# A change to a kernel

A Trainium2 kernel in Tile. Each change is traced through the code before it is run; then its result is given, and at the end why.

## The inputs

From the reference program:

~~~python
D_MODEL = 1024
BATCH = 1
SEQ = 256
DEPTH = 2
CTX_LEN = 256
GRID_W = 64
NORM_EPS = 1e-6
LRU_WIDTH = D_MODEL
LRU_BLOCKS = 16
LRU_BLOCK_W = LRU_WIDTH // LRU_BLOCKS
CONV_WIDTH = 4
RGLRU_C = 8.0
GLA_HEADS = 4
GLA_DK = D_MODEL // 2 // GLA_HEADS
GLA_DV = D_MODEL // GLA_HEADS
GLA_GATE_RANK = 16
GLA_TAU = 16.0
GLA_CHUNK = 64
ATT_HEADS = 8
ATT_KV_HEADS = 2
ATT_GROUP = ATT_HEADS // ATT_KV_HEADS
HEAD_DIM = 128
Q_BLOCK = 128
ROPE_THETA = 10000.0
ROPE_AXIS_DIM = HEAD_DIM // 2
D_FF = 4 * D_MODEL
N_BRANCHES = 3
BRANCH_WIDTH = D_MODEL
PROJ_WIDTHS = (LRU_WIDTH, LRU_WIDTH,
               GLA_HEADS * GLA_DK, GLA_HEADS * GLA_DK, GLA_HEADS * GLA_DV, GLA_HEADS * GLA_DV, 2 * GLA_GATE_RANK,
               ATT_HEADS * HEAD_DIM, ATT_KV_HEADS * HEAD_DIM, ATT_KV_HEADS * HEAD_DIM,
               N_BRANCHES * D_MODEL)
PROJ_SPLITS = tuple(sum(PROJ_WIDTHS[:i + 1]) for i in range(len(PROJ_WIDTHS) - 1))
D_PROJ = sum(PROJ_WIDTHS)
~~~

The reference program's inputs, by name, type and shape:

~~~text
x: float32 [1, 256, 1024]
c: float32 [1, 1024]
ctx: float32 [1, 256, 1024]
c_ctx: float32 [1024]
mod_w: float32 [2, 1024, 6144]
mod_b: float32 [2, 6144]
norm1_g: float32 [2, 1024]
norm2_g: float32 [2, 1024]
w_in: float32 [2, 1024, 9760]
conv_w: float32 [2, 4, 1024]
conv_b: float32 [2, 1024]
lru_a_w: float32 [2, 2, 16, 64, 64]
lru_a_b: float32 [2, 2, 1024]
lru_x_w: float32 [2, 2, 16, 64, 64]
lru_x_b: float32 [2, 2, 1024]
lru_lambda: float32 [2, 2, 1024]
gla_gate_w: float32 [2, 2, 16, 512]
gla_gate_b: float32 [2, 2, 512]
gla_norm_g: float32 [2, 256]
q_norm_g: float32 [2, 128]
k_norm_g: float32 [2, 128]
w_branch: float32 [2, 3, 1024, 1024]
w_out: float32 [2, 1024, 1024]
mlp_w1: float32 [2, 1024, 4096]
mlp_w2: float32 [2, 4096, 1024]
~~~

## The kernel

This version passes the check below.

~~~python
from contextlib import ExitStack
import concourse.bass as bass
import concourse.tile as tile
from concourse import mybir
from concourse._compat import with_exitstack
F32 = mybir.dt.float32
F32R = mybir.dt.float32r
U32 = mybir.dt.uint32
AF = mybir.ActivationFunctionType
ALU = mybir.AluOpType
PSUM = bass.MemoryType.PSUM
D = 1024
KT = 8
T = 512
EPS = 1e-6
NT2, NT1 = 10, 15
LYS0, LYS1 = (3, 2, 2, 1, 0), (3, 2, 2, 1, 0)
MG = (0, 0, 4, 8, 8), (0, 0, 4, 8, 8)
QORD = "q0mmfq1mmmfummm", "q0mmfq1mmmmmmf"
WSPB, EBB, G2B, WRB = 3, 1, 3, 3
NSPL = 5
WQ = 1
E_KC, E_QC, E_O, E_NEW, E_DEC, E_K, E_V, E_KT, E_PT = "V", "S", "S", "S", "G", "S", "S", "V", "V"
E_LYH, E_LXH, E_LXL = "S", "S", "V"
PMM = 4
NHP = 800
GZP, G0P = 2, 6
AHEAD = 800
L_SM, L_PT = 4.0, 1.5
M_A, M_S = 300, 2.0
NDVE = (0, 2, 5)
NL = 2
O_LX, O_LY, O_GQ, O_GK, O_GV, O_GR, O_GZ = 0, 1024, 2048, 2560, 3072, 4096, 5120
O_AQ, O_AK, O_AV, O_BG = 5152, 6176, 6432, 6688
PCOLS = {}
_n = 0
for _name, _w in (("n1", 8), ("n2", 8), ("modb", 48), ("cw", 32), ("cb", 8), ("ab", 16), ("xb", 16),
                  ("lam", 16), ("gb", 8), ("gng", 2), ("qg", 1), ("kg", 1)):
    PCOLS[_name] = (_n, _n + _w)
    _n += _w
NPAR = _n
def weight_order(l):
    o = []
    o += [("in", O_LY + 128 * i) for i in range(8)]
    o += [("in", O_LX + 128 * i) for i in range(8)]
    def head(h):
        return ([("in", O_GK + 128 * h), ("in", O_GQ + 128 * h)]
                + [("tok", O_GV + 256 * h, j) for j in range(4) if h % 2 == 0]
                + [("in", O_GR + 256 * h), ("in", O_GR + 256 * h + 128)])
    def merge(b, i):
        return [("br", b, i), ("in", O_BG + 1024 * b + 128 * i)]
    for h in range(2):
        o += head(h)
    for i in range(4):
        o += merge(0, i)
    o += head(2)
    for i in range(4, 8):
        o += merge(0, i)
    o += head(3)
    for c in (O_AK, O_AQ, O_AQ + 512):
        o += [("tok", c, j) for j in range(4)]
    for b in (1, 2):
        for i in range(8):
            o += merge(b, i)
    o += [("out", i) for i in range(8)]
    for c in range(5):
        if c < 4:
            o += [("w1", 8 * c + i) for i in range(8)]
        if c > 0:
            o += [("w2", c - 1, i) for i in range(8)]
    return o
class Tokens:
    def __init__(self, t, first):
        self.t, self.first = t, first
    def __getitem__(self, key):
        p, k, s = key
        return self.t[p, k, s.start - self.first:(T if s.stop is None else s.stop) - self.first]
@with_exitstack
def trunk_kernel(ctx: ExitStack, tc: tile.TileContext, out: bass.AP, d: dict):
    nc = tc.nc
    V, S, G, P = nc.vector, nc.scalar, nc.gpsimd, nc.tensor
    const = ctx.enter_context(tc.tile_pool(name="const", bufs=1))
    wraw = ctx.enter_context(tc.tile_pool(name="wraw", bufs=WRB))
    wsp = ctx.enter_context(tc.tile_pool(name="wsp", bufs=WSPB))
    hp = ctx.enter_context(tc.tile_pool(name="hp", bufs=1))
    yp = ctx.enter_context(tc.tile_pool(name="yp", bufs=2))
    bigp = ctx.enter_context(tc.tile_pool(name="bigp", bufs=1))
    lp = ctx.enter_context(tc.tile_pool(name="lp", bufs=1))
    t2 = ctx.enter_context(tc.tile_pool(name="t2", bufs=NT2))
    t1 = ctx.enter_context(tc.tile_pool(name="t1", bufs=NT1))
    g2 = ctx.enter_context(tc.tile_pool(name="g2", bufs=G2B))
    sm = ctx.enter_context(tc.tile_pool(name="sm", bufs=2))
    ps_mm = ctx.enter_context(tc.tile_pool(name="ps_mm", bufs=PMM, space=PSUM))
    ps_mx = ctx.enter_context(tc.tile_pool(name="ps_mx", bufs=8 - PMM, space=PSUM))
    def tmp():
        return t2.tile([128, 512], F32, name="t2")
    def gtmp():
        return g2.tile([128, 512], F32, name="g2")
    def tmp1(dt=F32, shape=(128, 256)):
        return t1.tile(list(shape), dt, name="t1")
    def rsqrt(dst, src, scale, eps):
        n = src.shape[-1]
        V.tensor_scalar(dst, src, scale, eps, op0=ALU.mult, op1=ALU.add)
        G.tensor_tensor(dst, dst, mhalf[:, :n], op=ALU.pow)
    def cp(e):
        return {"V": V.tensor_copy, "S": S.copy, "G": G.tensor_copy}[e]
    def mx():
        return ps_mx.tile([128, 512], F32, name="mx")
    ident = const.tile([128, 128], F32, name="ident")
    masks = const.tile([128, 2, 128], F32, name="masks")
    rmask = const.tile([128, 512], F32, name="rmask")
    par = const.tile([128, NL, NPAR], F32, name="par")
    cs = const.tile([128, KT, 32], F32, name="cs")
    ones = const.tile([128, 128], F32, name="ones")
    meanc = const.tile([128, 1], F32, name="meanc")
    epsc = const.tile([128, 1], F32, name="epsc")
    G.memset(cs, 0.0)
    c8 = const.tile([128, KT, 2], F32, name="c8")
    nc.sync.dma_start(c8, d["cs"])
    nc.sync.dma_start(ident, d["ident"])
    mhalf = const.tile([128, 16], F32, name="mhalf")
    G.memset(mhalf, -0.5)
    G.memset(ones, 1.0)
    G.memset(meanc, 1.0)
    G.memset(epsc, 1e-30)
    pick = const.tile([128, 2, 32], F32, name="pick")
    G.memset(pick, 0.0)
    for b in range(2):
        G.memset(pick[:, b, b:b + 1], 1.0)
    def pc(l, name, a=0, n=None):
        lo, hi = PCOLS[name]
        return par[:, l, lo + a:hi if n is None else lo + a + n]
    th = const.tile([128, KT, 2], F32, name="th")
    S.activation(th, c8, AF.Tanh, scale=0.5)
    V.scalar_tensor_tensor(th, th, 1.0, c8, op0=ALU.add, op1=ALU.mult)
    V.tensor_scalar(cs[:, :, 0:2], th, 0.5, None, op0=ALU.mult)
    def load_x():
        x = bigp.tile([128, KT, T], F32, name="big")
        for k in range(0, KT, 2):
            nc.sync.dma_start(x[:, k:k + 2, :], d["xt"][:, k:k + 2, :])
        return x
    x1 = load_x()
    nc.sync.dma_start(par, d["par"])
    order = {(l,) + w: i for i, (l, w) in enumerate((l, w) for l in range(NL) for w in weight_order(l))}
    def weight(*key, hi=None, lo=None, ahead=AHEAD):
        with tc.high_priority(ahead):
            r = wraw.tile([128, 1024], F32, name="wraw")
            nc.sync.dma_start(r, d["wt"][order[key]])
            wh = wsp.tile([128, 1024], F32R, name="wh")
            wl = wsp.tile([128, 1024], F32R, name="wl")
            if hi == "V":
                V.tensor_copy(wh, r)
            else:
                S.copy(wh, r)
            (G if lo == "G" else V).tensor_tensor(wl, r, wh.bitcast(F32), op=ALU.subtract)
        return wh, wl
    clock = [0.0]
    tasks = []
    busy = [False]
    def mm(o, a, b, **kw):
        clock[0] += b.shape[-1] * (4 if b.dtype == F32 else 1) / 2400
        P.matmul(o, a, b, **kw)
    def tp(o, a):
        clock[0] += a.shape[-1] * 2 / 2400
        P.transpose(o, a, ident)
    def step(t):
        busy[0] = True
        try:
            t[0] = clock[0] + next(t[1])
        except StopIteration:
            tasks.remove(t)
        busy[0] = False
    def tick():
        while not busy[0] and tasks:
            t = min(tasks, key=lambda t: t[0])
            if t[0] > clock[0]:
                break
            step(t)
    def spawn(gen):
        tasks.append([clock[0], gen])
    def finish(done=lambda: not tasks):
        while not done():
            t = min(tasks, key=lambda t: t[0])
            clock[0] = max(clock[0], t[0])
            step(t)
    done = set()
    def need(l, *us):
        finish(lambda: all((l, u) in done for u in us))
    def chain(*gens):
        for g in gens:
            yield from g
    def gemm(w, xh, xl, c0, c1=T):
        wh, wl = (a.rearrange("p (k m) -> p k m", k=8) for a in w)
        n = c1 - c0
        ps = ps_mm.tile([128, 512], F32, name="mm")
        for k in range(KT):
            a, b = xh[:, k, c0:c1], xl[:, k, c0:c1]
            tick()
            mm(ps[:, :n], wh[:, k, :], a, start=k == 0, stop=False)
            mm(ps[:, :n], wh[:, k, :], b, start=False, stop=False)
            mm(ps[:, :n], wl[:, k, :], a, start=False, stop=k == KT - 1)
        return ps[:, :n]
    def gemm_tok(l, c, hh, hl, ts):
        ps = {t: ps_mm.tile([128, 512], F32, name="mm") for t in ts}
        for j in range(4):
            wh, wl = (a.rearrange("p (k m) -> p k m", k=2) for a in weight(l, "tok", c, j))
            for t in ts:
                s = slice(128 * t, 128 * t + 128)
                for i in range(2):
                    k = 2 * j + i
                    tick()
                    mm(ps[t], hh[:, k, s], wh[:, i, :], start=k == 0, stop=False)
                    mm(ps[t], hh[:, k, s], wl[:, i, :], start=False, stop=False)
                    mm(ps[t], hl[:, k, s], wh[:, i, :], start=False, stop=k == KT - 1)
        return ps
    def split_to(hi, lo, src):
        S.copy(hi, src)
        V.tensor_tensor(lo, src, hi.bitcast(F32), op=ALU.subtract)
    modT = [lp.tile([128, 48, 2], F32, name=f"modT{l}") for l in range(NL)]
    def mod_cols(l, n, terms, nk, dsts):
        ps = mx()
        for k in range(nk):
            w, r = terms(k)
            for j in range(4):
                mm(ps[32 * j:32 * j + 32, :n], w, r(n * j), start=k == 0, stop=k == nk - 1)
        sb = tmp1()
        S.copy(sb[:, :n], ps[:, :n])
        yield 0.0
        pt = mx()
        m = n // 128
        for i in range(m):
            tp(pt[:, 128 * i:128 * i + 128], sb[:, 128 * i:128 * i + 128])
        src = pt[:, :n].rearrange("p (i j b) -> p j i b", i=m, j=4)[:, :, :, 0:2]
        q = 4 // len(dsts)
        for h, o in enumerate(dsts):
            dst = modT[l][:, o:o + q * m, :].rearrange("p (j i) b -> p j i b", j=q)
            bia = pc(l, "modb", o, q * m).rearrange("p (j i) -> p j i", j=q).unsqueeze(3).to_broadcast([128, q, m, 2])
            V.tensor_tensor(dst, src[:, q * h:q * h + q], bia, op=ALU.add)
    def mods(l, us, pace, nd=KT):
        halves = [(u, j) for u in us for j in range(2)]
        def load(u, j, k):
            with tc.high_priority(M_A):
                t = tmp()
                nc.sync.dma_start(t, d["mod_w"][l, u][:, k, 512 * j:512 * j + 512])
            return t
        def turn():
            if last:
                for _ in last[0]:
                    pass
                if last[2]:
                    done.add((l, last[1]))
        last = None
        for u, j in halves:
            bs = (0, 1) if l == 0 or u < 2 else (1,)
            acc = [tmp() for _ in bs]
            terms = [(pick[:, b, :], a) for a, b in zip(acc, bs)]
            nx = load(u, j, 0)
            for k in range(KT):
                t, nx = nx, load(u, j, k + 1) if k + 1 < KT else None
                if k >= nd:
                    terms.append((cs[:, k, :], t))
                    continue
                for a, b in zip(acc, bs):
                    c = cs[:, k, b:b + 1]
                    if k == 0:
                        S.activation(a, t, AF.Copy, scale=c)
                    else:
                        V.scalar_tensor_tensor(a, t, c, a, op0=ALU.mult, op1=ALU.add)
                yield pace
            yield M_S
            g = mod_cols(l, 128, lambda i, terms=terms: (terms[i][0], lambda c: terms[i][1][:, c:c + 128]),
                         len(terms), (4 * u if j == 0 else 8 + 4 * u,) if u < 2 else (8 * u + 4 * j,))
            next(g)
            turn()
            last = g, u, j
        yield pace
        turn()
    def mod_load(l, u, h, tag):
        t = yp.tile([128, KT, 2, 256], F32, name="modw", tag=tag)
        src = d["mod_w"][l, u]
        if u < 2:
            nc.sync.dma_start(t, src.rearrange("p k (h c) -> p k h c", h=2)[:, :, :, 256 * h:256 * h + 256])
        else:
            nc.sync.dma_start(t.rearrange("p k h c -> p k (h c)"), src[:, :, 512 * h:512 * h + 512])
        return t
    def mod_half(l, u, h, t):
        dsts = (4 * u + 2 * h, 8 + 4 * u + 2 * h) if u < 2 else (8 * u + 4 * h, 8 * u + 4 * h + 2)
        for _ in mod_cols(l, 128, lambda k: (cs[:, k, :], lambda c: t[:, k, c // 256, c % 256:c % 256 + 128]), KT,
                          dsts):
            pass
    def norm_stats(x, c0, c1=T):
        n = c1 - c0
        nt = n // 128
        acc = tmp()
        S.activation(acc[:, :n], x[:, 0, c0:c1], AF.Square)
        for k in range(1, KT):
            sq = tmp()
            S.activation(sq[:, :n], x[:, k, c0:c1], AF.Square)
            V.tensor_tensor(acc[:, :n], acc[:, :n], sq[:, :n], op=ALU.add)
        ps = mx()
        for t in range(nt):
            P.matmul(ps[:, t:t + 1], acc[:, 128 * t:128 * t + 128], meanc, start=True, stop=True)
        rs = sm.tile([128, 4], F32, name="rs")
        rsqrt(rs[:, :nt], ps[:, :nt], 1.0 / D, EPS)
        pb = mx()
        for t in range(nt):
            dg = tmp1()
            V.tensor_scalar(dg[:, :128], ident, rs[:, t:t + 1], None, op0=ALU.mult)
            P.matmul(pb[:, 128 * t:128 * t + 128], ones, dg[:, :128], start=True, stop=True)
        sb = tmp()
        S.copy(sb[:, :n], pb[:, :n])
        return pb, sb
    def norm_mul(l, which):
        a = sm.tile([128, 8, 2], F32, name="amul")
        g = pc(l, "n1" if which == 1 else "n2").unsqueeze(2).to_broadcast([128, 8, 2])
        return (hp.tile([128, KT, T], F32R, name="hh"), hp.tile([128, KT, T], F32R, name="hl"), a, g)
    def norm_apply(l, which, x, c0, c1, st, hn, ks):
        n = c1 - c0
        sh0, sc0 = (0, 8) if which == 1 else (24, 32)
        hh, hl, a, g = hn
        k0, k1, s0, s1 = ks[0], ks[-1] + 1, c0 // 256, c1 // 256
        V.scalar_tensor_tensor(a[:, k0:k1, s0:s1], modT[l][:, sc0 + k0:sc0 + k1, s0:s1], 1.0, g[:, k0:k1, s0:s1],
                               op0=ALU.add, op1=ALU.mult)
        for k in ks:
            h = tmp()
            if k % 2:
                G.tensor_tensor(h[:, :n], x[:, k, c0:c1], st[1][:, :n], op=ALU.mult)
            else:
                V.tensor_tensor(h[:, :n], x[:, k, c0:c1], st[0][:, :n], op=ALU.mult)
            for s in range(s0, s1):
                c = slice(256 * s - c0, 256 * s - c0 + 256)
                sc, sh = a[:, k, s:s + 1], modT[l][:, sh0 + k, s:s + 1]
                if k in NDVE:
                    V.tensor_scalar(h[:, c], h[:, c], sc, sh, op0=ALU.mult, op1=ALU.add)
                else:
                    S.activation(h[:, c], h[:, c], AF.Identity, scale=sc, bias=sh)
            split_to(hh[:, k, c0:c1], hl[:, k, c0:c1], h[:, :n])
    hn1 = norm_mul(0, 1)
    mq = [mod_load(0, q // 2, q % 2, ("yh", "yl")[q % 2]) for q in range(WQ)]
    first = [weight(0, "in", O_LY + 128 * i, hi="V", ahead=0) for i in range(2)]
    mq += [mod_load(0, q // 2, q % 2, ("yh", "yl")[q % 2]) for q in range(WQ, 4)]
    st = norm_stats(x1, 0)
    for q in range(4):
        mod_half(0, q // 2, q % 2, mq[q])
        norm_apply(0, 1, x1, 0, T, st, hn1, range(2 * q, 2 * q + 2))
    c2 = const.tile([128, NL, 2, 16], F32, name="c2")
    lam = const.tile([128, NL, 16], F32, name="lam")
    la = const.tile([128, NL, 16], F32, name="la")
    lb = const.tile([128, NL, 16], F32, name="lb")
    lc = const.tile([128, NL, 16], F32, name="lc")
    lo_, hi_ = PCOLS["lam"]
    V.tensor_copy(lam, par[:, :, lo_:hi_])
    S.activation(la, lam, AF.Abs)
    S.activation(la, la, AF.Exp, scale=-1.0)
    V.tensor_scalar(lb, la, 2.0, None, op0=ALU.add)
    V.reciprocal(lb, lb)
    V.tensor_tensor(la, la, lb, op=ALU.mult)
    V.tensor_tensor(lb, la, la, op=ALU.mult)
    V.tensor_scalar(lc, lb, 1.0 / 17, 1.0 / 15, op0=ALU.mult, op1=ALU.add)
    for n in (13, 11, 9, 7, 5, 3, 1):
        V.tensor_tensor(lc, lc, lb, op=ALU.mult)
        V.tensor_scalar(lc, lc, 1.0 / n, None, op0=ALU.add)
    V.tensor_tensor(lc, lc, la, op=ALU.mult)
    V.tensor_scalar(lam, lam, -1.0, 0.0, op0=ALU.mult, op1=ALU.max)
    V.scalar_tensor_tensor(lam, lc, 2.0, lam, op0=ALU.mult, op1=ALU.add)
    V.tensor_scalar(c2[:, :, 0, :], lam, -4.0, None, op0=ALU.mult)
    V.tensor_scalar(c2[:, :, 1, :], lam, 2.0, None, op0=ALU.mult)
    habx = const.tile([128, NL, 32], F32, name="habx")
    lo_, _ = PCOLS["ab"]
    _, hi_ = PCOLS["xb"]
    V.tensor_scalar(habx, par[:, :, lo_:hi_], 0.5, None, op0=ALU.mult)
    for l in range(NL):
        last = l == NL - 1
        c0 = 256 if last else 0
        n0 = T - c0
        x = x1
        hh, hl = hn1[:2]
        if l == 0:
            nc.sync.dma_start(masks, d["masks"])
            nc.sync.dma_start(rmask, d["rmask"])
        def ytiles(tag):
            if last:
                y = yp.tile([128, KT, T], F32R, name="yp", tag=tag)
                return Tokens(y, 0), Tokens(y, 256)
            return (Tokens(yp.tile([128, KT, T], F32R, name="yh"), 0), Tokens(yp.tile([128, KT, T], F32R, name="yl"), 0))
        y1h, y1l = ytiles("yh")
        ge = {}
        ws_ = [yp.tile([128, 4, 2, T], F32, name="lru", tag=t) for t in ("yh", "yl")]
        ws_.append((yp if last else bigp).tile([128, 4, 2, T], F32, name="lru", tag="yl" if last else "big"))
        def gate_y(i):
            w = first[i] if l == 0 and i < 2 else weight(l, "in", O_LY + 128 * i, hi=E_LYH)
            ps = gemm(w, hh, hl, c0)
            ge[i] = x[:, i, :256] if last else tmp()
            S.activation(ge[i], ps, AF.Gelu_apprx_tanh)
        xcs = {}
        def lru_conv(i):
            ps = gemm(weight(l, "in", O_LX + 128 * i, hi=E_LXH, lo=E_LXL, ahead=AHEAD if l or i > 1 else 0), hh, hl, 0)
            xc = xcs[i] = tmp()
            S.activation(xc, ps, AF.Identity, scale=pc(l, "cw", 8 + i, 1), bias=pc(l, "cb", i, 1))
            x3, p3 = (a.rearrange("p (s t) -> p s t", s=2) for a in (xc, ps))
            for k, (a, b) in ((0, (1, 256)), (2, (0, 255)), (3, (0, 254))):
                V.scalar_tensor_tensor(x3[:, :, a:b], p3[:, :, a + k - 1:b + k - 1], pc(l, "cw", 8 * k + i, 1),
                                       x3[:, :, a:b], op0=ALU.mult, op1=ALU.add)
        def lru_gates(i):
            xc = xcs.pop(i)
            gw = sm.tile([128, 4, 128], F32, name="gw")
            nc.sync.dma_start(gw, d["lruw"][l, i])
            rt, tt, ix = (t[:, i % 4] for t in ws_)
            for dd in range(2):
                for q, dst in ((0, rt), (1, ix)):
                    pg = mx()
                    P.matmul(pg, gw[:, 2 * dd + q, :], xc, start=True, stop=True)
                    S.activation(dst[:, dd, :], pg, AF.Tanh, scale=0.5,
                                 bias=habx[:, l, 16 * q + 8 * dd + i:16 * q + 8 * dd + i + 1])
                c2p = c2[:, l, 1, 8 * dd + i:8 * dd + i + 1]
                S.activation(tt[:, dd, :], rt[:, dd, :], AF.Tanh, scale=c2p, bias=c2p)
                V.scalar_tensor_tensor(ix[:, dd, :], ix[:, dd, :], 1.0, xc, op0=ALU.add, op1=ALU.mult)
        def lru_decay(i):
            rt = ws_[0][:, i % 4]
            for dd in range(2):
                c2m = c2[:, l, 0, 8 * dd + i:8 * dd + i + 1]
                S.activation(rt[:, dd, :], rt[:, dd, :], AF.Exp, scale=c2m, bias=c2m)
        def lru_scan(i):
            rt, tt, ix = (t[:, i % 4] for t in ws_)
            for dd in range(2):
                a, u, h = rt[:, dd, :], tt[:, dd, :], ix[:, dd, :]
                V.scalar_tensor_tensor(u, a, 1.0, u, op0=ALU.add, op1=ALU.mult)
                V.tensor_tensor(u, u, h, op=ALU.mult)
                if dd == 0:
                    V.tensor_tensor_scan(h, a, u, 0.0, op0=ALU.mult, op1=ALU.add)
                else:
                    V.tensor_tensor_scan(h[:, 255::-1], a[:, 255::-1], u[:, 255::-1], 0.0, op0=ALU.mult, op1=ALU.add)
                    V.tensor_tensor_scan(h[:, 511:255:-1], a[:, 511:255:-1], u[:, 511:255:-1], h[:, 0:1],
                                         op0=ALU.mult, op1=ALU.add)
            y = rt[:, 0, c0:]
            V.tensor_tensor(y, ix[:, 0, c0:], ix[:, 1, c0:], op=ALU.add)
            V.tensor_tensor(y, y, ge[i], op=ALU.mult)
            split_to(y1h[:, i, c0:], y1l[:, i, c0:], y)
        def gla_z():
            wz = tmp1(F32, (128, KT, 32))
            nc.sync.dma_start(wz, d["wz"][l])
            wzs = t2.tile([128, KT, 64], F32R, name="wzs", tag="t2")
            split_to(wzs[:, :, :32], wzs[:, :, 32:], wz)
            pz = mx()
            for k in range(KT):
                def hi():
                    P.matmul(pz[:64, :], wzs[:, k, :], hh[:, k, :], start=k == 0, stop=k == KT - 1)
                if k == 0:
                    hi()
                P.matmul(pz[:32, :], wzs[:, k, :32], hl[:, k, :], start=False, stop=False)
                if k:
                    hi()
            zt = tmp()
            zs = t2.tile([128, 512], F32R, name="zs", tag="t2")
            S.copy(zt[:32, :], pz[32:64, :])
            V.tensor_tensor(zt[:32, :], pz[:32, :], zt[:32, :], op=ALU.add)
            S.copy(zs[:32, :], zt[:32, :])
            S.copy(zs[64:96, :], zt[:32, :])
            V.tensor_tensor(zs[32:64, :], zt[:32, :], zs[:32, :].bitcast(F32), op=ALU.subtract)
            return zs
        def c64(t):
            return t.rearrange("p (c t) -> p c t", c=8)
        def gla_gates(h):
            gts = []
            eb = sm.tile([128, 2, 512], F32, name="eb", bufs=EBB)
            gwr = tmp1(F32, (128, 2, 128))
            nc.sync.dma_start(gwr[:96], d["glaw"][l, :, :, 128 * h:128 * h + 128])
            gws = tmp1(F32R, (128, 2, 128))
            S.copy(gws[:96], gwr[:96])
            V.tensor_tensor(gws[64:96], gwr[64:96], gws[64:96].bitcast(F32), op=ALU.subtract)
            for dd in range(2):
                pg = mx()
                P.matmul(pg, gws[:96, dd, :], zs[:96, :], start=True, stop=True)
                bz = pc(l, "gb", 4 * dd + h, 1)
                e, g = eb[:, dd, :], tmp()
                S.activation(e, pg, AF.Abs, bias=bz)
                V.tensor_scalar(g, pg, bz, 0.0, op0=ALU.add, op1=ALU.min)
                gts.append((e, g))
            S.activation(eb, eb, AF.Exp, scale=-1.0)
            S.activation(eb, eb, AF.Ln, bias=1.0)
            bs = []
            for dd, (e, g) in enumerate(gts):
                V.tensor_tensor(g, g, e, op=ALU.subtract)
                if dd == 0:
                    V.tensor_tensor_scan(e, rmask, g, 0.0, op0=ALU.mult, op1=ALU.add)
                else:
                    V.tensor_tensor_scan(e[:, ::-1], rmask, g[:, ::-1], 0.0, op0=ALU.mult, op1=ALU.add)
                bs.append(e)
            return bs
        LYS = LYS0, LYS1
        ly = iter(range(8))
        for j in range(LYS[l][0]):
            gate_y(next(ly))
        lru_conv(0)
        for i in range(0, 8, 2):
            lru_conv(i + 1)
            lru_gates(i)
            if i < 6:
                lru_conv(i + 2)
            lru_gates(i + 1)
            for j in range(2):
                lru_decay(i + j)
            tt = ws_[1][:, i % 4:i % 4 + 2]
            S.activation(tt, tt, AF.Sqrt, scale=0.25, bias=epsc)
            for j in range(LYS[l][i // 2 + 1]):
                gate_y(next(ly))
            for j in range(2):
                lru_scan(i + j)
            if i == GZP:
                zs = gla_z()
            if i == G0P:
                gates0 = gla_gates(0)
        hg = sm.tile([128, 2], F32, name="hg")
        V.tensor_scalar(hg, pc(l, "gng"), 0.5, None, op0=ALU.mult)
        y2h, y2l = ytiles("yl")
        v2 = {}
        def gla(h):
            bs = gla_gates(h) if h else gates0
            pk = gemm(weight(l, "in", O_GK + 128 * h), hh, hl, 0)
            k_ = tmp()
            cp(E_K)(k_, pk)
            pq = gemm(weight(l, "in", O_GQ + 128 * h), hh, hl, c0)
            q_ = tmp()
            S.activation(q_[:, c0:], pq, AF.Copy, scale=128.0 ** -0.5)
            if h % 2 == 0:
                for t, ps in gemm_tok(l, O_GV + 256 * h, hh, hl, range(4)).items():
                    for a in range(2):
                        v2[h + a, t] = tmp1()
                        cp(E_V)(v2[h + a, t], ps[:, 256 * a:256 * a + 256])
            v_ = [v2.pop((h, t)) for t in range(4)]
            lo = c0 // 64
            nq = 8 - lo
            t0 = c0 // 128
            st = [[None] * 4 for _ in range(2)]
            pts, qhs = [], []
            for dd in range(2):
                b = c64(bs[dd])
                il, im = (63, 31) if dd == 0 else (0, 32)
                f0, f1 = (0, 1) if dd == 0 else (1, 0)
                bl = b[:, :, il:il + 1]
                bm = b[:, lo:, im:im + 1]
                e2, e1 = tmp(), tmp()
                V.tensor_tensor(c64(e2), bl.to_broadcast([128, 8, 64]), b, op=ALU.subtract)
                S.activation(e2, e2, AF.Exp, scale=1.0 / 16)
                S.activation(e1, bs[dd], AF.Exp, scale=1.0 / 16)
                e1p = e1.rearrange("p (t f c) -> p t f c", t=4, f=2)
                dec = sm.tile([128, 4, 2], F32, name="dec")
                cp(E_DEC)(dec, e1p[:, :, :, il])
                e2p = e2.rearrange("p (t f c) -> p t f c", t=4, f=2)
                kp = k_.rearrange("p (t f c) -> p t f c", t=4, f=2)
                qp = q_.rearrange("p (t f c) -> p t f c", t=4, f=2)
                kh = e2
                khp = kh.rearrange("p (t f c) -> p t f c", t=4, f=2)
                V.tensor_tensor(khp, kp, e2p, op=ALU.mult)
                kc = tmp1(F32, (128, 4, 64))
                cp(E_KC)(kc, khp[:, :, f0, :])
                V.tensor_tensor(khp[:, :, f0, :], kc, dec[:, :, f1].unsqueeze(2).to_broadcast([128, 4, 64]),
                                op=ALU.mult)
                decp = sm.tile([128, 4], F32, name="decp")
                V.tensor_tensor(decp, dec[:, :, 0], dec[:, :, 1], op=ALU.mult)
                qh = e1
                qhp = qh.rearrange("p (t f c) -> p t f c", t=4, f=2)
                V.tensor_tensor(qhp[:, t0:], qp[:, t0:], e1p[:, t0:], op=ALU.mult)
                qc = tmp1(F32, (128, 4, 64))
                cp(E_QC)(qc[:, t0:], qhp[:, t0:, f1, :])
                V.tensor_tensor(qhp[:, t0:, f1, :], qc[:, t0:],
                                dec[:, t0:, f0].unsqueeze(2).to_broadcast([128, 4 - t0, 64]), op=ALU.mult)
                qhs.append(qh)
                em, en = tmp(), tmp()
                V.tensor_tensor(c64(em)[:, lo:], b[:, lo:], bm.to_broadcast([128, nq, 64]), op=ALU.subtract)
                S.activation(en[:, c0:], em[:, c0:], AF.Exp, scale=-1.0 / 16)
                S.activation(em[:, c0:], em[:, c0:], AF.Exp, scale=1.0 / 16)
                V.tensor_tensor(em[:, c0:], em[:, c0:], q_[:, c0:], op=ALU.mult)
                V.tensor_tensor(en[:, c0:], en[:, c0:], k_[:, c0:], op=ALU.mult)
                psc = mx()
                for t in range(t0, 4):
                    c = slice(128 * t, 128 * t + 128)
                    P.matmul(psc[:, c], en[:, c], em[:, c], start=True, stop=True)
                for t in range(t0, 4):
                    P.matmul(psc[64 * f0:64 * f0 + 64, 128 * t + 64 * f1:128 * t + 64 * f1 + 64],
                             kc[:, t, :], qc[:, t, :], start=True, stop=True)
                pt = tmp().rearrange("p (t c) -> p t c", t=4)
                G.memset(pt[:, t0:], 0.0)
                V.copy_predicated(pt[:, t0:, :], masks[:, dd:dd + 1, :].to_broadcast([128, 4 - t0, 128]).bitcast(U32),
                                  psc.rearrange("p (t c) -> p t c", t=4)[:, t0:, :])
                pts.append(pt)
                seq = (0, 1, 2, 3) if dd == 0 else (1, 0, 3, 2)
                pkt = mx()
                for t in seq[:3]:
                    P.transpose(pkt[:, 128 * t:128 * t + 128], kh[:, 128 * t:128 * t + 128], ident)
                kt = tmp()
                if dd == 0:
                    cp(E_KT)(kt[:, :384], pkt[:, :384])
                else:
                    S.copy(kt[:, :256], pkt[:, :256])
                    S.copy(kt[:, 384:], pkt[:, 384:])
                cur = None
                for j, t in enumerate(seq):
                    st[dd][t] = cur
                    if j == 3:
                        break
                    pu = mx()
                    P.matmul(pu[:, :256], kt[:, 128 * t:128 * t + 128], v_[t], start=True, stop=True)
                    new = tmp1()
                    if cur is None:
                        cp(E_NEW)(new, pu[:, :256])
                    else:
                        V.scalar_tensor_tensor(new, cur, decp[:, t:t + 1], pu[:, :256], op0=ALU.mult, op1=ALU.add)
                    cur = new
            pt = tmp().rearrange("p (t c) -> p t c", t=4)
            V.tensor_tensor(pt[:, t0:], pts[0][:, t0:], pts[1][:, t0:], op=ALU.add)
            ss = sm.tile([128, 4], F32, name="gss")
            rs = sm.tile([128, 4], F32, name="grs")
            on = [tmp1() for _ in range(4 - t0)]
            for t in range(t0, 4):
                c = slice(128 * t, 128 * t + 128)
                po = mx()
                mm = [(pt[:, t, :], v_[t])]
                mm += [(qhs[dd][:, c], st[dd][t]) for dd in range(2) if st[dd][t] is not None]
                for j, (a, b) in enumerate(mm):
                    P.matmul(po[:, :256], a, b, start=j == 0, stop=j == len(mm) - 1)
                o = on[t - t0]
                S.activation(o, po[:, :256], AF.Square, accum_out=ss[:, t:t + 1])
                cp(E_O)(o, po[:, :256])
            rsqrt(rs[:, t0:], ss[:, t0:], 1.0 / 256, EPS)
            for t in range(t0, 4):
                o = on[t - t0]
                V.tensor_scalar(o, o, rs[:, t:t + 1], None, op0=ALU.mult)
            for j in range(2):
                pr = gemm(weight(l, "in", O_GR + 256 * h + 128 * j), hh, hl, c0)
                y = tmp()
                S.activation(y[:, c0:], pr, AF.Tanh, scale=0.5)
                V.scalar_tensor_tensor(y[:, c0:], y[:, c0:], 1.0, pr, op0=ALU.add, op1=ALU.mult)
                po = mx()
                for t in range(t0, 4):
                    P.transpose(po[:, 128 * t:128 * t + 128], on[t - t0][:, 128 * j:128 * j + 128], ident)
                V.scalar_tensor_tensor(y[:, c0:], po[:, c0:], hg[:, j:j + 1], y[:, c0:],
                                       op0=ALU.mult, op1=ALU.mult)
                split_to(y2h[:, 2 * h + j, c0:], y2l[:, 2 * h + j, c0:], y[:, c0:])
        m = None
        def merge(b, i, yh, yl):
            pb = gemm(weight(l, "br", b, i), yh, yl, c0)
            pg = gemm(weight(l, "in", O_BG + 1024 * b + 128 * i), hh, hl, c0)
            g = gtmp()
            S.activation(g[:, c0:], pg, AF.Tanh, scale=0.5)
            if b == 0:
                V.scalar_tensor_tensor(m[:, i, :], g[:, c0:], 1.0, pb, op0=ALU.add, op1=ALU.mult)
            else:
                V.scalar_tensor_tensor(g[:, c0:], g[:, c0:], 1.0, pb, op0=ALU.add, op1=ALU.mult)
                V.tensor_tensor(m[:, i, :], m[:, i, :], g[:, c0:], op=ALU.add)
            if b == 2:
                split_to(mh[:, i, c0:], ml[:, i, c0:], m[:, i, :])
        m = x[:, :, :256] if last else bigp.tile([128, KT, T], F32, name="big")
        for h in range(4):
            gla(h)
            for i in range(MG[l][h], MG[l][h + 1]):
                merge(0, i, y1h, y1l)
        rt_ = tmp().rearrange("p (a b) -> p a b", a=4)
        nc.sync.dma_start(rt_, d["ropeg"][l])
        cst = tmp().rearrange("p (a b c) -> p a b c", a=2, b=2)
        nc.sync.dma_start(cst, d["ropec"])
        tab = [tmp().rearrange("p (a b c) -> p a b c", a=2, b=2) for _ in range(2)]
        for a in range(2):
            for b in range(2):
                V.tensor_tensor(tab[a][:, b], cst[:, b],
                                rt_[:, 2 * a + b:2 * a + b + 1, :].to_broadcast([128, 2, 128]), op=ALU.mult)
        def rope(dst, src, a, t):
            tw = tmp1()
            s3 = src.rearrange("p (h x) -> p h x", h=2)
            d3 = dst.rearrange("p (h x) -> p h x", h=2)
            s5 = src.rearrange("p (q f x) -> p q f x", q=4, f=2)
            t5 = tw.rearrange("p (q f x) -> p q f x", q=4, f=2)
            sn = tab[a][:, 1, t].rearrange("p (q f x) -> p q f x", q=2, f=2)
            for h in range(2):
                V.tensor_tensor(t5[:, 2 * h:2 * h + 2], s5[:, 2 * h:2 * h + 2, ::-1, :], sn, op=ALU.mult)
            V.tensor_tensor(d3, s3, tab[a][:, 0, t].unsqueeze(1).to_broadcast([128, 2, 128]), op=ALU.mult)
            V.tensor_tensor(dst, dst, tw, op=ALU.add)
        ssk = sm.tile([128, 8], F32, name="ssk")
        ks = [tmp1() for _ in range(4)]
        av = []
        for t, ps in gemm_tok(l, O_AK, hh, hl, range(4)).items():
            for j in range(2):
                S.activation(ks[t][:, 128 * j:128 * j + 128], ps[:, 128 * j:128 * j + 128], AF.Square,
                             accum_out=ssk[:, 2 * t + j:2 * t + j + 1])
            S.copy(ks[t], ps[:, :256])
            a = tmp1()
            V.tensor_copy(a, ps[:, 256:])
            av.append(a)
        rsk = sm.tile([128, 8], F32, name="rsk")
        rsqrt(rsk, ssk, 1.0 / 128, EPS)
        for t in range(4):
            for j in range(2):
                V.tensor_scalar(ks[t][:, 128 * j:128 * j + 128], ks[t][:, 128 * j:128 * j + 128],
                                rsk[:, 2 * t + j:2 * t + j + 1], None, op0=ALU.mult)
            if t >= 2:
                kr = tmp1()
                rope(kr, ks[t], 1, t - 2)
                ks[t] = kr
        kT = []
        for j in range(2):
            pt = mx()
            for t in range(4):
                P.transpose(pt[:, 128 * t:128 * t + 128], ks[t][:, 128 * j:128 * j + 128], ident)
            k_ = tmp()
            S.activation(k_[:, :256], pt[:, :256], AF.Copy, scale=pc(l, "kg"))
            S.copy(k_[:, 256:], pt[:, 256:])
            kT.append(k_)
        y3h, y3l = ytiles("yl")
        t0 = c0 // 128
        def gqa_q(j):
            qT = []
            ssq = sm.tile([128, 4, 4 - t0], F32, name="ssq")
            qss = {}
            for t, pq in gemm_tok(l, O_AQ + 512 * j, hh, hl, range(t0, 4)).items():
                for g in range(2):
                    ps = pq[:, 256 * g:256 * g + 256]
                    q = tmp1()
                    for a in range(2):
                        S.activation(q[:, 128 * a:128 * a + 128], ps[:, 128 * a:128 * a + 128], AF.Square,
                                     accum_out=ssq[:, 2 * g + a, t - t0:t - t0 + 1])
                    if t < 2:
                        S.copy(q, ps)
                    else:
                        rope(q, ps, 0, t - 2)
                    qss[g, t] = q
            for g in range(2):
                for a in range(2):
                    pt = mx()
                    for t in range(t0, 4):
                        P.transpose(pt[:, 128 * t:128 * t + 128], qss[g, t][:, 128 * a:128 * a + 128], ident)
                    q = tmp()
                    if not last:
                        S.activation(q[:, :256], pt[:, :256], AF.Copy, scale=pc(l, "qg"))
                    S.copy(q[:, 256:], pt[:, 256:])
                    qT.append(q)
            rs = sm.tile([128, 4, 4 - t0], F32, name="rsq")
            rsqrt(rs.rearrange("p a b -> p (a b)"), ssq.rearrange("p a b -> p (a b)"), 1.0, 128.0 * EPS)
            return qT, rs
        def attend(j, gs, qT, rs):
            for g in gs:
                po = mx()
                for t in range(t0, 4):
                    nk = 4 if t >= 2 else 2
                    r = rs[:, g, t - t0:t - t0 + 1]
                    psc = mx()
                    mm(psc[:, :128 * nk], qT[g][:, 128 * t:128 * t + 128], kT[j][:, :128 * nk], start=True, stop=True)
                    mxs = sm.tile([128, 4], F32, name="mxs", bufs=4)
                    V.tensor_reduce(mxs[:, 0:1], psc[:, :128 * nk], axis=mybir.AxisListType.X, op=ALU.max)
                    V.tensor_scalar(mxs[:, 1:2], mxs[:, 0:1], r, -1.0, op0=ALU.mult, op1=ALU.mult)
                    p = tmp()
                    S.activation(p[:, :128 * nk], psc[:, :128 * nk], AF.Exp, scale=r, bias=mxs[:, 1:2],
                                 accum_out=mxs[:, 2:3])
                    V.reciprocal(mxs[:, 3:4], mxs[:, 2:3])
                    V.tensor_scalar(p[:, :128 * nk], p[:, :128 * nk], mxs[:, 3:4], None, op0=ALU.mult)
                    yield L_SM
                    pt = mx()
                    for i in range(nk):
                        tp(pt[:, 128 * i:128 * i + 128], p[:, 128 * i:128 * i + 128])
                    pT = tmp()
                    cp(E_PT)(pT[:, :128 * nk], pt[:, :128 * nk])
                    yield L_PT
                    for i in range(nk):
                        mm(po[:, 128 * t:128 * t + 128], av[i][:, 128 * j:128 * j + 128],
                           pT[:, 128 * i:128 * i + 128], start=i == 0, stop=i == nk - 1)
                split_to(y3h[:, 4 * j + g, c0:], y3l[:, 4 * j + g, c0:], po[:, c0:])
        mi = iter(range(8))
        qs = {}
        for st_ in QORD[l]:
            if st_ == "q":
                qs[len(qs)] = gqa_q(len(qs))
            elif st_ in "01":
                for g in ((0, 1), (2, 3)):
                    spawn(attend(int(st_), g, *qs[int(st_)]))
            elif st_ == "f":
                finish()
            elif st_ == "m":
                merge(1, next(mi), y2h, y2l)
            elif st_ == "u" and l == 0:
                spawn(mods(0, range(2, 6), 2.8, KT - 2))
        if l:
            finish()
        mh, ml = ytiles("yh")
        for i in range(8):
            merge(2, i, y3h, y3l)
        need(l, 2)
        ga = sm.tile([128, 8, 2], F32, name="ga1")
        V.tensor_scalar(ga, modT[l][:, 16:24, :], 0.5, None, op0=ALU.mult)
        if l == 0:
            x = load_x()
        def residual(i, ps, s0, a, b):
            for s in range(a // 256, b // 256):
                c = slice(256 * s, 256 * s + 256)
                V.scalar_tensor_tensor(x[:, i, c], ps[:, 256 * s - a:256 * s - a + 256], s0[:, i, s:s + 1], x[:, i, c],
                                       op0=ALU.mult, op1=ALU.add)
        hn = None
        halves = ((256, 512),) if last else ((0, 256), (256, 512))
        if last:
            mq = [mod_load(l, 5, h, ("yh", "yl")[h]) for h in range(2)]
        for a, b in halves:
            for i in range(8):
                residual(i, gemm(weight(l, "out", i), mh, ml, a, b), ga, a, b)
            if hn is None:
                hn = norm_mul(l, 2)
            if last:
                mod_half(l, 5, 0, mq[0])
            with tc.high_priority(NHP):
                st = norm_stats(x, a, b)
            if last:
                mod_half(l, 5, 1, mq[1])
                done.add((l, 5))
            need(l, 3, 4)
            with tc.high_priority(NHP):
                norm_apply(l, 2, x, a, b, st, hn, range(8))
        hh, hl = hn[:2]
        hid = {}
        def up(c, i, a, b):
            uh, ul = hid[c]
            ps = gemm(weight(l, "w1", 8 * c + i), hh, hl, a, b)
            r, r2 = gtmp()[:, :b - a], gtmp()[:, :b - a]
            S.activation(r, ps, AF.Relu)
            V.scalar_tensor_tensor(r2, ps, 0.0, r, op0=ALU.max, op1=ALU.mult)
            split_to(uh[:, i, a:b], ul[:, i, a:b], r2)
        def down(c, i, a, b):
            residual(i, gemm(weight(l, "w2", c, i), *hid[c], a, b), modT[l][:, 40:48, :], a, b)
        for c in range(5):
            if c < 4:
                hid[c] = ytiles(("yh", "yl")[c % 2])
                n = NSPL if c == 0 and not last else 0
                for a, b in halves:
                    for i in range(n):
                        up(c, i, a, b)
                for i in range(n, 8):
                    up(c, i, c0, T)
            if c == 0:
                need(l, 5)
            if c == 4 and not last:
                need(1, 0, 1)
                hn1 = norm_mul(l + 1, 1)
                for a, b in halves[::-1]:
                    for i in range(8):
                        down(3, i, a, b)
                    with tc.high_priority(NHP):
                        norm_apply(l + 1, 1, x, a, b, norm_stats(x, a, b), hn1, range(8))
            elif c > 0:
                for i in range(8):
                    down(c - 1, i, c0, T)
                    if c == 4:
                        nc.sync.dma_start(out[:, i, :], x[:, i, 256:])
            if l == 0 and c == 0:
                spawn(mods(1, range(5), 4.5))
        x1 = x
_DIN = ("wt", "mod_w", "xt", "cs", "par", "lruw", "glaw", "wz", "ropeg", "ropec", "ident", "masks", "rmask")
def layout(inp):
    import numpy as np
    f = np.float32
    A = {k: np.asarray(v) for k, v in inp.items()}
    a = {}
    def ktile(w, c, n):
        return w[:, c:c + n].reshape(8, 128, n).transpose(1, 0, 2)
    tiles = []
    for l in range(NL):
        for w in weight_order(l):
            if w[0] == "in":
                tiles.append(ktile(A["w_in"][l], w[1], 128))
            elif w[0] == "tok":
                tiles.append(ktile(A["w_in"][l], w[1], 512)[:, 2 * w[2]:2 * w[2] + 2])
            elif w[0] == "br":
                tiles.append(ktile(A["w_branch"][l, w[1]], 128 * w[2], 128))
            elif w[0] == "out":
                tiles.append(ktile(A["w_out"][l], 128 * w[1], 128))
            elif w[0] == "w1":
                tiles.append(ktile(A["mlp_w1"][l], 128 * w[1], 128))
            else:
                tiles.append(ktile(A["mlp_w2"][l][1024 * w[1]:1024 * w[1] + 1024], 128 * w[2], 128))
    a["wt"] = np.stack([t.reshape(128, 1024) for t in tiles])
    mw = A["mod_w"].reshape(NL, 8, 128, 12, 512)
    mw = mw[:, :, :, [0, 2, 1, 3] + list(range(4, 12))]
    a["mod_w"] = np.ascontiguousarray(mw.reshape(NL, 8, 128, 6, 1024).transpose(0, 3, 2, 1, 4))
    xt = np.concatenate([A["ctx"][0], A["x"][0]], axis=0).T
    a["xt"] = np.ascontiguousarray(xt.reshape(8, 128, T).transpose(1, 0, 2))
    a["cs"] = np.stack([A["c_ctx"].reshape(8, 128).T, A["c"][0].reshape(8, 128).T], axis=2)
    par = np.zeros((128, NL, NPAR), f)
    def put(l, name, v):
        lo, hi = PCOLS[name]
        par[:, l, lo:hi] = v.reshape(hi - lo, 128).T
    for l in range(NL):
        put(l, "n1", A["norm1_g"][l])
        put(l, "n2", A["norm2_g"][l])
        put(l, "modb", A["mod_b"][l])
        put(l, "cw", A["conv_w"][l])
        put(l, "cb", A["conv_b"][l])
        put(l, "ab", A["lru_a_b"][l])
        put(l, "xb", A["lru_x_b"][l])
        put(l, "lam", A["lru_lambda"][l])
        put(l, "gb", A["gla_gate_b"][l])
        put(l, "gng", A["gla_norm_g"][l])
        put(l, "qg", A["q_norm_g"][l])
        put(l, "kg", A["k_norm_g"][l])
    a["par"] = par
    lruw = np.zeros((NL, 8, 128, 4, 128), f)
    for dd in range(2):
        for q, name in enumerate(("lru_a_w", "lru_x_w")):
            w = A[name][:, dd].reshape(NL, 8, 2, 64, 64)
            for s in range(2):
                lruw[:, :, 64 * s:64 * s + 64, 2 * dd + q, 64 * s:64 * s + 64] = w[:, :, s]
    a["lruw"] = lruw
    glaw = np.zeros((NL, 3, 32, 2, 512), f)
    for dd in range(2):
        glaw[:, :, 16 * dd:16 * dd + 16, dd] = A["gla_gate_w"][:, None, dd]
    glaw = glaw.reshape(NL, 96, 2, 512)
    a["glaw"] = glaw
    a["wz"] = np.stack([ktile(A["w_in"][l], O_GZ, 32) for l in range(NL)])
    dim = np.arange(128)
    swap = dim ^ 32
    rg = np.stack([A["q_norm_g"], A["q_norm_g"][:, swap], A["k_norm_g"], A["k_norm_g"][:, swap]], axis=1)
    a["ropeg"] = np.ascontiguousarray(np.broadcast_to(rg[:, None], (NL, 128, 4, 128)))
    t = np.arange(256)
    inv = (f(10000.0) ** (-np.arange(0, 64, 2, dtype=f) / f(64))).astype(f)
    ang = np.where(dim[None] < 64, (t // 64).astype(f)[:, None], (t % 64).astype(f)[:, None]) * inv[dim % 32][None]
    ang = ang.astype(f)
    sgn = np.where(dim % 64 < 32, f(-1), f(1))
    rc = np.stack([np.cos(ang), np.sin(ang) * sgn[None]]).astype(f)
    a["ropec"] = np.ascontiguousarray(rc.reshape(2, 2, 128, 128).transpose(2, 0, 1, 3))
    a["ident"] = np.eye(128, dtype=f)
    j = np.arange(128)
    a["masks"] = np.stack([(j[:, None] <= j[None]).astype(f), (j[:, None] >= j[None]).astype(f)], axis=1)
    a["rmask"] = np.ascontiguousarray(np.broadcast_to((np.arange(T) % 64 != 0).astype(f), (128, T)))
    return {k: np.ascontiguousarray(v) for k, v in a.items()}
def kernel(**inputs):
    import numpy as np
    import concourse.bacc as bacc
    from concourse.bass_utils import run_bass_kernel_spmd
    nc = bacc.Bacc("TRN2", target_bir_lowering=False, num_devices=1)
    arrays = layout(inputs)
    d = {n: nc.dram_tensor(n, arrays[n].shape, F32, kind="ExternalInput").ap() for n in _DIN}
    out = nc.dram_tensor("out", (128, 8, 256), F32, kind="ExternalOutput").ap()
    with tile.TileContext(nc) as tc:
        trunk_kernel(tc, out, d)
    r = run_bass_kernel_spmd(nc, [arrays], core_ids=[0])
    o = np.asarray(r.results[0]["out"])
    return np.ascontiguousarray(o.transpose(2, 1, 0).reshape(1, 256, 1024))
~~~

## The check

Each version is built for the chip and then run in the instruction-level simulator with its race detector on. The run must end, and the outputs must be finite and agree with the reference within bounds. A version can fail by a data race, a semaphore race, a deadlock, NaN or inf, wrong values, a read of memory that it has not written, or a refusal by the build. The simulator fills memory that was never written with NaN and refuses most reads of bytes that still belong to an earlier tile. Tile gives a tile its slot at its first write; tiles of one tag take their slots in the order in which the code first writes them, while other ready work may be reordered; a deadlock over slots is found when the kernel is built.

## Change 1, to the kernel above

~~~diff
--- before.py
+++ after.py
@@ -487,6 +487,21 @@
                     V.tensor_tensor_scan(e[:, ::-1], rmask, g[:, ::-1], 0.0, op0=ALU.mult, op1=ALU.add)
                 bs.append(e)
             return bs
+        v2 = {}
+        def gla_proj(h):
+            pk = gemm(weight(l, "in", O_GK + 128 * h), hh, hl, 0)
+            k_ = tmp()
+            cp(E_K)(k_, pk)
+            pq = gemm(weight(l, "in", O_GQ + 128 * h), hh, hl, c0)
+            q_ = tmp()
+            S.activation(q_[:, c0:], pq, AF.Copy, scale=128.0 ** -0.5)
+            if h % 2 == 0:
+                for t, ps in gemm_tok(l, O_GV + 256 * h, hh, hl, range(4)).items():
+                    for a in range(2):
+                        v2[h + a, t] = tmp1()
+                        cp(E_V)(v2[h + a, t], ps[:, 256 * a:256 * a + 256])
+            v_ = [v2.pop((h, t)) for t in range(4)]
+            return k_, q_, v_
         LYS = LYS0, LYS1
         ly = iter(range(8))
         for j in range(LYS[l][0]):
@@ -504,35 +519,22 @@
             S.activation(tt, tt, AF.Sqrt, scale=0.25, bias=epsc)
             for j in range(LYS[l][i // 2 + 1]):
                 gate_y(next(ly))
+            if i == G0P:
+                first_head = gla_gates(0), gla_proj(0)
             for j in range(2):
                 lru_scan(i + j)
             if i == GZP:
                 zs = gla_z()
-            if i == G0P:
-                gates0 = gla_gates(0)
         hg = sm.tile([128, 2], F32, name="hg")
         V.tensor_scalar(hg, pc(l, "gng"), 0.5, None, op0=ALU.mult)
         y2h, y2l = ytiles("yl")
-        v2 = {}
         def gla(h):
-            bs = gla_gates(h) if h else gates0
-            pk = gemm(weight(l, "in", O_GK + 128 * h), hh, hl, 0)
-            k_ = tmp()
-            cp(E_K)(k_, pk)
-            pq = gemm(weight(l, "in", O_GQ + 128 * h), hh, hl, c0)
-            q_ = tmp()
-            S.activation(q_[:, c0:], pq, AF.Copy, scale=128.0 ** -0.5)
-            if h % 2 == 0:
-                for t, ps in gemm_tok(l, O_GV + 256 * h, hh, hl, range(4)).items():
-                    for a in range(2):
-                        v2[h + a, t] = tmp1()
-                        cp(E_V)(v2[h + a, t], ps[:, 256 * a:256 * a + 256])
-            v_ = [v2.pop((h, t)) for t in range(4)]
+            bs, (k_, q_, v_) = (gla_gates(h), gla_proj(h)) if h else first_head
             lo = c0 // 64
             nq = 8 - lo
             t0 = c0 // 128
             st = [[None] * 4 for _ in range(2)]
-            pts, qhs = [], []
+            pts, qhs, kts = [], [], []
             for dd in range(2):
                 b = c64(bs[dd])
                 il, im = (63, 31) if dd == 0 else (0, 32)
@@ -594,6 +596,9 @@
                 else:
                     S.copy(kt[:, :256], pkt[:, :256])
                     S.copy(kt[:, 384:], pkt[:, 384:])
+                kts.append((kt, decp))
+            for dd, (kt, decp) in enumerate(kts):
+                seq = (0, 1, 2, 3) if dd == 0 else (1, 0, 3, 2)
                 cur = None
                 for j, t in enumerate(seq):
                     st[dd][t] = cur
@@ -626,6 +631,7 @@
             for t in range(t0, 4):
                 o = on[t - t0]
                 V.tensor_scalar(o, o, rs[:, t:t + 1], None, op0=ALU.mult)
+            ys = []
             for j in range(2):
                 pr = gemm(weight(l, "in", O_GR + 256 * h + 128 * j), hh, hl, c0)
                 y = tmp()
~~~

### Trace

1. Hunks in order.
   - Hunk 1: `v2` and a new `gla_proj(h)` (K, Q and V projections; tags `t2`, `t1`, `mm`) are defined before the LRU loop.
   - Hunk 2: at `i == G0P`, `gla_gates(0), gla_proj(0)` run before `lru_scan` instead of the gates alone after it. `gla` takes `k_, q_, v_` from `first_head`. A list `kts` is added.
   - Hunk 3: `kts.append((kt, decp))`. The state loop (`pu`, `new`) moves after both directions, with `seq` recomputed.
   - Hunk 4: `ys = []`, never used.

2. Are names bound before use? `zs` is made at `i == GZP` (2) and `gla_gates(0)` runs at 6. `first_head` is bound there. `weight` looks tiles up with `order[key]`, so the fetch order is free. `ys` is inert. Closed.

3. Does the early projection exceed `t2` (NT2 = 10)? In layer 0, `gate_y` has run 3+2+2+1+0 = 8 times, so `ge[6]` and `ge[7]` are live, plus `zs`, two `g`, `k_` and `q_`: 7 tiles. The `lru_scan` calls that free `ge` need no new `t2` tile. In layer 1 `ge` lies in `x`. Closed.

4. Small tags. `decp` now has two live tiles and `sm` has bufs=2; both are freed by the state loop before the next head. For `t1` (15), 8 `v2` tiles and 6 states make 14, and one `sb` of a pending `mods` makes 15. `kc` and `qc` end with the `psc` matmuls. The first `on` tile follows `po` of t=0, whose completion frees `v_[0]` and `st[1][0]`. Fits.

5. `t2` inside `gla`, at dd=1, when `en` is first written. Live tiles:
   - `zs` (heads 1 to 3 still read it), `k_`, `q_`;
   - `qhs[0]`, `pts[0]`, read after the loops;
   - new: `kt` of dd=0, since its `pu` matmuls now come after dd=1;
   - `e2` (as `kh`) and `e1` (as `qh`) of dd=1, then `em`, `en`.

   That is 10. Before the change `kt` of dd=0 could be freed first, giving 9. In layer 0 no `mods` task exists yet (`"u"` comes later in `QORD`), so 10 of 10 fits, and `pt` takes a slot after `q_` or `k_` has had its last read.

6. Is another `t2` tile live in layer 1? `spawn(mods(1, range(5), 4.5))` starts after c=0 of layer 0: 10 halves, each with 8 yields of 4.5 and one of 2. A full-width gemm ticks every 3·512/2400 = 0.64, so 4.5 becomes 5.12 and 2 becomes 2.56: about 43.5 per half.
   - c=1..3: 48 gemms × 5.12 = 246, about 5.65 halves. `need(1, 0, 1)` needs the turn after the fifth half, already reached.
   - `down(3)` in halves: 16 × 2.56 = 41, to about 6.65.
   - Layer 1: 8 `gate_y` × 2.56 and 8 `lru_conv` × 5.12 = 61, to about 8.1.
   - `gla_proj(0)`: 5.12 + 2.56 + 20.5 = 28, to about 8.75 of 10.

   The task is unfinished by more than a whole half. While it is suspended inside a half, one `acc` is live (`bs` is `(1,)` for u ≥ 2), often with a prefetched `nx` too. `nx` can be consumed early by its `scalar_tensor_tensor`; `acc` cannot go before `mod_cols`.

7. Totals in layer 1, `gla(0)`, dd=1: 10 + `acc` = 11 for 10 slots. The old total was 9 + 1 = 10, which agrees with the passing version.

8. Can any of the ten be freed first by reordering?
   - `kt` of dd=0: its reader writes `pu = mx()`. Tiles of tag `mx` are first written in code order, and `psc` and `pkt` of dd=1 precede it. `psc` needs `matmul(psc[:, c], en[:, c], em[:, c])`, hence `en`.
   - `acc`: read by `mod_cols`, whose `ps = mx()` is written later still; any remaining loads need `t2` tiles after `en`.
   - `kh`: read by transposes into `pkt`, after `psc`.
   - `qhs` feed `po`, also a later `mx`; `pts[0]` is read only by the add with `pts[1]`, which needs `psc`; `zs` feeds the next head's `pg`, again `mx`.
   - `em`, `k_`, `q_`: their last readers need `en`, or feed `psc`.

   All ten wait for `en`, and `en` waits for a slot. The cycle holds.

9. Ordering of data: the moved state loop reads `kt`, `v_` and `decp` through tracked tiles, so Tile supplies the waits. No race or stale read appears.

10. Weighing: layer 0 fits exactly. Layer 1 head 0 needs an eleventh `t2` slot because `kt` of dd=0 now outlives dd=1 while the background modulation task holds `acc`. The margin in step 6 exceeds one half of the task, so this should be met on every schedule. The forecast is a slot deadlock found when the kernel is built.

Verdict before the run: it deadlocks (chance of passing: 6 in 100).

### Result

The version deadlocked.

~~~text
DeadlockException: Deadlock detected!
Tile t2_11053 (needed by I-11055, InstActivation from kernel.py::573) is waiting for a slot of tag 't2' (without tag= or offset=, a tile's tag is its name) of pool 't2' (bufs=10); all of that tag's slots are held by t2_10774, t2_10810, t2_10935, t2_10998, t2_11026, t2_11033, t2_11035, t2_11036, t2_11052, zs_10443.
Tile mm_11426 (needed by I-11427, InstMatmult from kernel.py::162) is waiting for a slot of tag 'mm' (without tag= or offset=, a tile's tag is its name) of pool 'ps_mm' (bufs=4); all of that tag's slots are held by mm_11126, mm_11169, mm_11231, mm_11267.
Tile wh_11539 (needed by I-11541, InstTensorCopy from kernel.py::154) is waiting for a slot of tag 'wh' (without tag= or offset=, a tile's tag is its name) of pool 'wsp' (bufs=3); all of that tag's slots are held by wh_11422, wh_11462, wh_11505.
Tile wraw_11639 (needed by I-11640, InstDMACopy from kernel.py::148) is waiting for a slot of tag 'wraw' (without tag= or offset=, a tile's tag is its name) of pool 'wraw' (bufs=3); all of that tag's slots are held by wraw_11537, wraw_11571, wraw_11605.
If the tiles on a line above must be live at the same time, raise bufs= for their tag or give some of them another tag.
  line 943, in kernel: with tile.TileContext(nc) as tc:
~~~

## Trying a fix

Steps 5 to 8 found this fault. `t2_11053` is `en` of dd=1, first written by the Activation at line 573; its neighbour `t2_11052` is `em`. Of the ten holders, `t2_11033` is likely the first `kt`, `t2_10935` likely `acc`, and `zs_10443` is `zs`.

~~~diff
--- before.py
+++ after.py
@@ -591,5 +591,5 @@
                 for t in seq[:3]:
                     P.transpose(pkt[:, 128 * t:128 * t + 128], kh[:, 128 * t:128 * t + 128], ident)
-                kt = tmp()
+                kt = gtmp()
                 if dd == 0:
                     cp(E_KT)(kt[:, :384], pkt[:, :384])
~~~

Both `kt` tiles move to `g2`, whose three slots hold two of them; `merge` and `up` use that tag only outside the head. The `t2` peak at `en` returns to nine plus `acc`, exactly ten. No space is added, whereas an eleventh `t2` slot needs 2 KiB per partition in a nearly full SBUF. The remaining risk is a second peak in `t1`, counted at fifteen of fifteen, or another fault hidden by the build failure. Chance of passing: 88 in 100.

The patched version passed the check.

The run confirms the patch, though only in the check and not on a chip. It cures the fault: `kt` leaves `t2`, and the early projection and the moved state loop stay. It gives up slack in `g2`, whose three slots now also serve the two `kt` tiles of a head, so `merge` and the next head's `kt` share them. The feared second peak in `t1` did not block. `ys` stays unused.

## Why change 1 failed

The deciding rule is stated with the check: tiles of one tag are first written in code order, so a reader whose output is a later `mx` tile cannot run ahead of an earlier one. In the original kernel the `pu` matmuls of dd=0 stood before dd=1's `psc`, so `kt` could be released without waiting for `en`.

On a chip. The build stops while the instructions are being ordered, so no program exists and nothing reaches a chip.

The trace in hindsight. The forecast was right, and by the real cause. Steps 5, 7 and 8 decided it, and the printed holders fit their count.

Step 6 is off in its margin: "about 8.75 of 10" leaves out that `mod_cols` calls `mm` and `tp`, which advance `clock`. That is 1.81 per half for u<2 and 0.96 after, about 11 over eight halves, a quarter of a half, giving about 9.0. So "unfinished by more than a whole half" is not established, and step 10, which rests on that margin ("exceeds one half of the task"), repeats the fault. If the tile numbered 10935 is `acc`, as is likely, the ids agree: it follows `q_`, likely 10810, so a half began during the V projection, where step 6 has none. That the task was unfinished still holds.

Step 4 reaches fifteen `t1` tiles by joining two layers. At head 0 of layer 0 no `mods` task exists, so no `sb` is pending. In layer 1, where one can be, `t0` is 2: the first `on` tile follows `po` of t=2, not of t=0, and no `po` reads `st[0][1]` or `st[1][0]`, so six states need not be live together. The count is too high, and the conclusion that `t1` fits stands.

The patched version bears the cause out: with `kt` in `g2` and nothing else changed, the build no longer deadlocks.

To carry over. When a loop is split so that a tile's last reader moves behind the next iteration, recount that tag's live tiles at the next iteration's peak, including tiles held by interleaved background tasks. Then check whether the moved reader itself waits, through another tag's order, on the tile that lacks a slot.
